# A change to a kernel

A Trainium2 kernel in raw Bass. Each change is traced through the code before it is run; then its result is given, and at the end why.

## The inputs

From the reference program:

~~~python
D_MODEL = 1024
BATCH = 1
SEQ = 1024
DEPTH = 2
DEC_BATCH = 8
DEC_SEQ = 8
PAST_LEN = 8192
PAGE_SIZE = 128
N_HEADS = 8
QK_NOPE = 128
QK_ROPE = 64
V_DIM = 128
Q_LORA = 512
KV_LORA = 256
ROPE_THETA = 10000.0
Q_BLOCK = 128
ATTN_GATE = N_HEADS * V_DIM
ATTN_IN = Q_LORA + KV_LORA + QK_ROPE + ATTN_GATE
SM_SCALE = 1.0 / math.sqrt(QK_NOPE + QK_ROPE)
NEG_INF = -1e30
LRU_WIDTH = D_MODEL
LRU_BLOCKS = 4
LRU_BW = LRU_WIDTH // LRU_BLOCKS
CONV_W = 4
LRU_C = 8.0
NORM_EPS = 1e-6
N_ATTN = (DEPTH + 1) // 2
N_REC = DEPTH // 2
kernel_name = "hybrid_mla_rglru_adaln_decode_step"
~~~

The reference program's inputs, by name, type and shape:

~~~text
x_prompt: float32 [1, 1024, 1024]
x_sample: float32 [8, 8, 1024]
c_prompt: float32 [1, 1024]
c_sample: float32 [8, 1024]
cache_ckv: float32 [1, 640, 128, 256]
cache_kpe: float32 [1, 640, 128, 64]
page_table: int32 [8, 64]
state_conv: float32 [1, 8, 3, 1024]
state_h: float32 [1, 8, 1024]
norm_g: float32 [2, 1024]
w_ada: float32 [2, 1024, 3072]
b_ada: float32 [2, 3072]
final_g: float32 [1024]
a_w_in: float32 [1, 1024, 1856]
a_g_q: float32 [1, 512]
a_w_qb: float32 [1, 512, 1536]
a_g_kv: float32 [1, 256]
a_w_uk: float32 [1, 256, 8, 128]
a_w_uv: float32 [1, 256, 8, 128]
a_w_o: float32 [1, 1024, 1024]
r_w_in: float32 [1, 1024, 2048]
r_conv_w: float32 [1, 4, 1024]
r_conv_b: float32 [1, 1024]
r_w_a: float32 [1, 4, 256, 256]
r_b_a: float32 [1, 4, 256]
r_w_x: float32 [1, 4, 256, 256]
r_b_x: float32 [1, 4, 256]
r_lam: float32 [1, 1024]
r_w_o: float32 [1, 1024, 1024]
~~~

## The kernel

This version passes the check below. Parts that the changes do not touch are left out, as marked.

~~~python
import math
from contextlib import ExitStack
import numpy as np
import concourse.bass as bass
import concourse.mybir as mybir
from concourse.alu_op_type import AluOpType as ALU
ACT = mybir.ActivationFunctionType
AX = mybir.AxisListType
F32, F32R, BF16, I32 = mybir.dt.float32, mybir.dt.float32r, mybir.dt.bfloat16, mybir.dt.int32
ds = bass.ds
P = 128
D = 1024
KC = D // P
NP, NB, NTOK = 1024, 8, 8
NS = NB * NTOK
T = NP + NS
# ... lines 17 to 33 left out
    def __init__(self, eng, sem, base=0):
        self.eng, self.sem, self.base, self.n = eng, sem, base, 0
# ... lines 36 to 48 left out
    pe.matmul(out, w_hi, x_hi, start=start, stop=False)
    pe.matmul(out, w_hi, x_lo, start=False, stop=False)
    return pe.matmul(out, w_lo, x_hi, start=False, stop=stop)
# ... lines 52 to 67 left out
def first_modulation(nc, bank, io, k, u_T, xn_T, c_T, w):
    NF = 4
    with ExitStack() as ctx:
        sb = lambda name, shape, dt=F32: ctx.enter_context(nc.sbuf_tensor(name, shape, dt))
        sem = k["semaphore"]
# ... lines 73 to 85 left out
        w_hi_d, w_lo_d = sem("first_w_hi"), sem("first_w_lo")
# ... lines 87 to 97 left out
        with nc.Block() as block:
# ... lines 99 to 128 left out
            def _(pool):
                for b in range(2):
                    pool.wait_ge(w_hi_d, b + 1)
                    pool.tensor_tensor(w["lo"][:, b, :, :], w["raw"][:, b, :, :], w["hi"][:, b, :, :].bitcast(F32), ALU.subtract
                                       ).then_inc(w_lo_d, 1)
            @block.scalar
            def _(act):
# ... lines 136 to 141 left out
                def keep(t):
                    b, n = t % 2, n_rows(t)
                    act.wait_ge(x_turned, t + 1)
                    act.activation(xn_T[:, :, t * P:t * P + n],
                                   bank[:, 4 + 2 * b:6 + 2 * b, :].rearrange("p a (c n) -> p (a c) n", n=P)[:, :, 0:n],
                                   ACT.Copy).then_inc(x_out, 1)
# ... lines 148 to 158 left out
                for b in range(2):
                    act.wait_ge(w_in[b], 16)
                    act.activation(w["hi"][:, b, :, :], w["raw"][:, b, :, :], ACT.Copy).then_inc(w_hi_d, 1)
            @block.vector
            def _(dve):
# ... lines 164 to 166 left out
                def normalise(t):
                    n = n_rows(t)
                    dve.wait_ge(sq_done, t + 1)
                    dve.tensor_scalar(stat[0:n, t, 1:2], stat[0:n, t, 0:1], 1.0 / D, EPS, ALU.mult, ALU.add).then_inc(ms_done, 1)
# ... lines 171 to 174 left out
                def keep(f):
                    dve.wait_ge(part_done, f + 1)
                    dve.tensor_copy(mod_raw[:, f, :], bank[:, f % 2, :]).then_inc(part_out, 1)
# ... lines 178 to 223 left out
def first_projection(nc, bank, io, k, u_T, a, arena, c_T, w, outs):
    N, NF, NBUF = len(IN0_ORDER), 8, 3
    ADA = (4, 5, 10, 11, 6, 7, 8, 9)
    with ExitStack() as ctx:
        sb = lambda n, shape, dt=F32: ctx.enter_context(nc.sbuf_tensor(n, shape, dt))
        sem = k["semaphore"]
        x_hi, x_lo = sb("in0_x_hi", [P, KC, T], F32R), sb("in0_x_lo", [P, KC, T], F32R)
        w_raw, w_hi, w_lo = w["raw"], w["hi"], w["lo"]
# ... lines 232 to 236 left out
        part = lambda at, n: arena[:, at:at + n]
# ... lines 238 to 258 left out
        with nc.Block() as block:
            @block.sync
            def _(sp):
                def load(i):
# ... lines 263 to 265 left out
                    sp.dma_start(w_raw[:, i % 2, :, :], in0_weights(io, i)).then_inc(w_in[i % 2], 16)
# ... lines 267 to 271 left out
                def store(t):
# ... lines 273 to 289 left out
                sp.dma_start(bias_rows, io["b_ada"][1:2, 0:2 * D].rearrange("l (k p) -> (l k) p", p=P)).then_inc(bias_in, 16)
# ... lines 291 to 308 left out
            def _(act):
                def split(i):
                    act.wait_ge(w_in[i % 2], 16 * (i // 2))
                    act.wait_ge(u_done, i - 1)
                    act.activation(w_hi[:, i % 2, :, :], w_raw[:, i % 2, :, :], ACT.Copy).then_inc(w_hi_done, 1)
                def evacuate(i):
# ... lines 315 to 317 left out
                    act.activation(rows4(u_T[:, IN0_ORDER[i], :]), quarters(region(i % 2)),
                                   ACT.Silu if IN0_ORDER[i] >= Z_M else ACT.Copy).then_inc(u_out, 1)
# ... lines 320 to 324 left out
                def keep_rows(t, r, at):
# ... lines 326 to 329 left out
                    act.activation(rows_out[0:n, t % NBUF, :], region(r)[0:n, at, 0:KVL + ROPE], ACT.Copy).then_inc(rows_kept, 1)
                for kc in range(KC):
                    act.wait_ge(h_prompt, kc + 1)
                    act.wait_ge(h_sample, kc + 1)
                    act.activation(x_hi[:, kc, :], xn_T[:, kc, :], ACT.Copy).then_inc(hi_done, 1)
# ... lines 335 to 362 left out
            def _(dve):
# ... lines 364 to 372 left out
                def keep_ada(n, r):
# ... lines 374 to 377 left out
                    layer, col = ADA[n] // 6, 512 * (ADA[n] % 6 - 4)
                    dve.tensor_copy(k["gate_parts"][:, layer, col:col + 512], region(r)[:, 0, :]).then_inc(ada_out, 1)
# ... lines 380 to 382 left out
                    dve.tensor_tensor(gate, gate, gate_b[:, layer, col:col + 512], ALU.add).then_inc(gate_added, 1)
# ... lines 384 to 394 left out
                for kc in range(KC):
# ... lines 396 to 398 left out
                    dve.tensor_tensor(x_lo[:, kc, :], xn_T[:, kc, :], x_hi[:, kc, :].bitcast(F32), ALU.subtract).then_inc(lo_done, 1)
# ... lines 400 to 437 left out
            def _(pe):
# ... lines 439 to 462 left out
                def turn_rows(t, r, at):
                    n = n_rows(t)
                    cols = slice(P * t, P * t + n)
                    for c in range(VC):
                        pe.transpose(region(r)[0:n, at, P * c:P * c + P], u_T[:, QC + c, cols], k["ident"][:])
                    pe.transpose(region(r)[0:n, at, KVL:KVL + ROPE], kpe[0:ROPE, cols], k["ident"][0:ROPE, 0:ROPE]).then_inc(rows_turned, 1)
# ... lines 469 to 559 left out
def prompt_attention(nc, bank, io, k, u_T, a, g_mid):
    NPAIR, U, STEPS, GROUPS = H // 2, 9, 16, 24
    with ExitStack() as ctx:
        sb = lambda n, shape, dt=F32: ctx.enter_context(nc.sbuf_tensor(n, shape, dt))
        sem = k["semaphore"]
# ... lines 565 to 584 left out
        unit, a_ev, d_ev, qpe_zero = sem("unit"), sem("a_ev"), sem("d_ev"), sem("qpe_zero")
        s_done, rowmax, m_done, e_done, r_done, pn_done = (sem(n) for n in ("s_done", "rowmax", "m_done", "e_done", "r_done", "pn_done"))
        pt_ps, pt_sb, pv_done, o_out = (sem(n) for n in ("pt_ps", "pt_sb", "pv_done", "o_out"))
        spilled, last_spilled, qr_in, kpe_first = sem("spilled"), sem("last_spilled"), sem("qr_first"), sem("kpe_first")
# ... lines 589 to 594 left out
        with nc.Block() as block:
            @block.sync
            def _(sp):
# ... lines 598 to 605 left out
                def spill(z, spilled):
                    sp.dma_start(g_mid[ds(z, 2)].rearrange("c p t -> p c t"), u_T[:, ds(z + Z_M, 2), 0:NP]).then_inc(spilled, 16)
# ... lines 608 to 618 left out
                sp.wait_ge(spilled, 16 * (NPAIR - 1))
# ... lines 620 to 624 left out
            def _(pool):
                pool.wait_ge(spilled, 16 * (NPAIR - 1))
# ... lines 627 to 632 left out
            def _(act):
                act.activation(a["kpe_hh"][:], a["kpe"][:, 0:NP], ACT.Copy).then_inc(kpe_hi, 1)
                act.activation(a["kpe_s"], a["kpe"][:, NP:T], ACT.Copy).then_inc(kpe_hi, 1)
                with act.Fori(0, NPAIR) as pr:
                    act.wait_ge(unit, pr * U + 1)
                    act.activation(w_uk_T[:].rearrange("p h c -> p (h c)"), bank[:, 0, :], ACT.Copy).then_inc(a_ev, 1)
                    act.wait_ge(unit, pr * U + 2)
                    act.activation(rows4(pe_cos), quarters(region(1)), ACT.Copy).then_inc(a_ev, 1)
                    for h in range(2):
                        act.wait_ge(unit, pr * U + (3 + 2 * h))
                        act.activation(rows4(q_hi[:, h, :]), quarters(region(0)), ACT.Copy).then_inc(a_ev, 1)
                        act.activation(q_s[:, h, :], region(0)[:, 3, TQ - NS:TQ], ACT.Copy).then_inc(a_ev, 1)
                    act.wait_ge(d_ev, pr * D_N + 4)
                    act.activation(pe_hi[:], pe_rot[:, 0:NP], ACT.Copy).then_inc(a_ev, 1)
                    act.activation(q_stack[0:ROPE, 0, :], pe_rot[0:ROPE, 0:NP], ACT.Copy).then_inc(a_ev, 1)
                    act.activation(q_stack[0:ROPE, 1, :], pe_rot[ROPE:P, 0:NP], ACT.Copy).then_inc(a_ev, 1)
                    act.wait_ge(unit, pr * U + 6)
                    act.activation(v_all[:].rearrange("p (a b) n -> p a (b n)", a=4), region(1), ACT.Copy).then_inc(a_ev, 1)
                    for h in range(2):
                        act.wait_ge(unit, pr * U + (7 + h))
                        act.activation(rows4(k_hi[:, h, :]), region(h)[:, :, 0:256], ACT.Copy).then_inc(a_ev, 1)
# ... lines 654 to 678 left out
            def _(dve):
# ... lines 680 to 682 left out
                dve.tensor_tensor(a["kpe_ll"][:], a["kpe"][:, 0:NP], a["kpe_hh"][:].bitcast(F32), ALU.subtract).then_inc(kpe_lo, 1)
                with dve.Fori(0, NPAIR) as pr:
                    def low(u, a_n, out, ps, hi):
                        dve.wait_ge(a_ev, pr * A_N + a_n)
                        dve.tensor_tensor(out, ps, hi.bitcast(F32), ALU.subtract).then_inc(d_ev, 1)
# ... lines 688 to 695 left out
                    for h in range(2):
                        r = slice(ROPE * h, ROPE * h + ROPE)
                        dve.tensor_tensor(q_stack[ROPE:P, h, :], pe_rot[r, 0:NP], pe_hi[r, :].bitcast(F32), ALU.subtract).then_inc(d_ev, 1)
# ... lines 699 to 857 left out
def decode_attention(nc, bank, io, k, u_T, a, outs):
# ... lines 859 to 863 left out
    with ExitStack() as ctx:
        sb = lambda n, shape, dt=F32: ctx.enter_context(nc.sbuf_tensor(n, shape, dt))
        sem = k["semaphore"]
# ... lines 867 to 901 left out
        with nc.Block() as block:
            @block.sync
            def _(sp):
                sp.dma_start(ckv_new, outs[4][0].rearrange("b t c -> t b c")).then_inc(new_in, 16)
# ... lines 906 to 930 left out
            def _(act):
                for s in range(2):
                    half = slice(HALF * s, HALF * s + HALF)
                    act.activation(kpe_new[half, :, :], a["kpe_s"][half, :].rearrange("p (r s t) -> p r s t", s=2, t=NTOK)[:, :, s, :],
                                   ACT.Copy).then_inc(kpe_set, 1)
# ... lines 936 to 940 left out
                act.activation(p_newT, bank[0:NTOK, PT_BANK + 1, :], ACT.Copy).then_inc(new_tk, 1)
# ... lines 942 to 956 left out
                def keep(x, q):
                    act.wait_ge(pt_ps, 4 * x + q + 1)
                    if x:
                        act.wait_ge(v_quad, 4 * (x - 1) + q + 1)
                    act.activation(probT(q), bank[:, PT_BANK + q % 2, :], ACT.Copy).then_inc(pt_sb, 1)
# ... lines 962 to 974 left out
                act.activation(o_T[:, :, NB - 2:NB, :],
                               bank[:, O_BANK + 1, KVL:2 * KVL].rearrange("p (c b q) -> p c b q", c=VC, b=2), ACT.Copy).then_inc(o_kept, 1)
# ... lines 977 to 1050 left out
            def _(pe):
# ... lines 1052 to 1136 left out
                pe.wait_ge(wuv_in, 32)
                pe.wait_ge(o_kept, NPAIR)
                for h in range(H):
                    for c in range(VC):
# ... lines 1141 to 1154 stand in the diff
        gain = sb("gain", [P, D]) if final else None
        g_raw = free
        g_ld = [sem(f"g_ld{b}") for b in range(2)]
        g_of = lambda t, b, n: g_T[:, :, ds(t * P, n)] if spilled is None or n < P else g_raw[:, b, :].rearrange("p (c t) -> p c t", c=KC)
        st = sb("stat", [P, 2, 4])
        w_ld = [sem(f"w_ld{b}") for b in range(NRAW)]
# ... lines 1161 to 1163 left out
        w_hi_d, w_lo_d, g_hi_d, g_lo_d, gate_ps, gate_sb = (sem(n) for n in ("w_hi_d", "w_lo_d", "g_hi_d", "g_lo_d", "gate_ps", "gate_sb"))
        y_done, gated, added, sq_d, ms_d, std_d, rstd_d, xn_d, turned, kept = (
            sem(n) for n in ("y_done", "gated", "added", "sq_d", "ms_d", "std_d", "rstd_d", "xn_d", "turned", "kept"))
# ... lines 1167 to 1173 left out
        def early(t):
            return isinstance(t, int) and t < 2
        with nc.Block() as block:
            @block.sync
            def _(sp):
# ... lines 1179 to 1187 stand in the diff
                    if c == 1 and final:
                        sp.dma_start(gain[:], io["final_g"].rearrange("(o d) -> o d", o=1).broadcast_to([P, D])).then_inc(gain_in, 16)
                def tile(t, b, n, half):
                    if not early(t):
                        sp.wait_ge(added, t - 1)
                    sp.dma_start(x_in[0:n, b, :], residual(t)).then_inc(x_ld[b], 16)
                def save(t, b, n, half):
                    sp.wait_ge(rstd_d if final else added, t + 1)
                    if final:
                        sp.wait_ge(kept, t + 1)
                    sp.dma_start(then["store"](t) if final else then["scratch"](t), (x_n if final else x_new)[0:n, b, :]
# ... lines 1199 to 1201 left out
                with sp.Fori(0, 3) as i:
                    for b in range(2):
                        if spilled is not None:
# ... lines 1205 to 1215 left out
            def _(pool):
                def tile(t, b, n, half):
                    pool.wait_ge(x_ld[b], half * 16 + 16)
                    pool.wait_ge(gated, t + 1)
# ... lines 1220 to 1222 left out
            def _(act):
                def high(t, b, n):
                    if not early(t):
                        act.wait_ge(y_done, t - 1)
# ... lines 1227 to 1238 stand in the diff
                def normalise(t, b, n):
                    act.wait_ge(added, t + 1)
                    if not early(t) and final:
                        act.wait_ge(stored[b], (t - b) * 8)
                    if not early(t) and not final:
# ... lines 1244 to 1246 left out
                    act.activation(x_n[0:n, b, :], x_new[0:n, b, :], ACT.Square, accum_out=st[0:n, b, 0:1]).then_inc(sq_d, 1)
# ... lines 1248 to 1252 left out
                    act.activation(x_n[0:n, b, :], x_new[0:n, b, :], ACT.Copy, scale=st[0:n, b, 3:4]).then_inc(xn_d, 1)
                def keep(t, b, n):
                    if not final:
                        act.wait_ge(turned, t + 1)
                        act.activation(then["xn_T"][:, :, ds(t * P, n)],
                                       bank[:, 4 + 2 * b:6 + 2 * b, :].rearrange("p a (c n) -> p (a c) n", n=P)[:, :, 0:n],
                                       ACT.Copy).then_inc(kept, 1)
                def tile(t, b):
                    normalise(t, b, P)
                    high(t + 2, b, P)
                    keep(t, b, P)
# ... lines 1264 to 1269 left out
                high(NT - 1, 0, NS)
                keep(NT - 3, 0, P)
                for t, n in ((NT - 2, P), (NT - 1, NS)):
                    normalise(t, t % 2, n)
                    keep(t, t % 2, n)
            @block.vector
            def _(dve):
                def low(t, b, n):
# ... lines 1278 to 1288 stand in the diff
                def finish(t, b, n, decode):
                    dve.wait_ge(y_done, t + 1)
                    if not early(t):
                        dve.wait_ge(xn_d, t - 1)
                        dve.wait_ge(added, t - 1)
                        if not final:
                            dve.wait_ge(stored[b], (t - b) * 8)
                    dve.tensor_tensor(x_new[0:n, b, :].rearrange("p (a n) -> p a n", a=2), bank[0:n, 2 * b:2 * b + 2, :],
                                      gates[0:n, decode, :].rearrange("p (a n) -> p a n", a=2), ALU.mult).then_inc(gated, 1)
                    dve.wait_ge(sq_d, t + 1)
                    dve.tensor_scalar(st[0:n, b, 1:2], st[0:n, b, 0:1], 1.0 / D, EPS, ALU.mult, ALU.add).then_inc(ms_d, 1)
                    dve.wait_ge(std_d, t + 1)
                    dve.reciprocal(st[0:n, b, 3:4], st[0:n, b, 2:3]).then_inc(rstd_d, 1)
                    if final:
# ... lines 1303 to 1313 left out
                low(NT - 1, 0, NS)
# ... lines 1315 to 1317 left out
            def _(pe):
                for n in range(2):
                    cols = slice(512 * n, 512 * n + 512)
                    pe.matmul(bank[:, 4 + n, :], k["sel_p"][:], k["gate_parts"][:, layer, cols], start=True, stop=True)
                    mm = pe.matmul(bank[0:NS, 6 + n, :], k["sel_s"][:], k["gate_parts"][:, layer, cols], start=True, stop=True)
                mm.then_inc(gate_ps, 1)
                def products(t, b, n):
                    pe.wait_ge(g_lo_d, t + 1)
# ... lines 1326 to 1337 stand in the diff
                        return
                    pe.wait_ge(xn_d, t + 1)
                    if early(t):
                        pe.wait_ge(gate_sb, 2)
# ... lines 1342 to 1350 left out
                with pe.Fori(1, NT // 2) as i:
                    for b in range(2):
                        products(i * 2 + b, b, P)
                        turn(i * 2 if b else i * 2 - 1, 1 - b, P)
# ... lines 1355 to 1361 stand in the diff
    SPLIT_X = {x_(2): 0, x_(4): 1, x_(6): 2, z_(0): 3}
    ROOTS = {x_(4): 0, x_(6): 1, z_(0): 2, z_(2): 3}
    SLOT, count = {}, 0
    for unit in ORDER:
        SLOT[unit] = count
        count += 4 if unit[0] == "g" else 1
    of_weights = lambda i: x_(i) if i < KC else z_(i - KC)
    weights_of = lambda unit: unit[1] + (KC if unit[0] == "z" else 0)
    region = lambda s: bank[:, 4 * (s % 2):4 * (s % 2) + 4, :]
    xn_T, feat = u_T[:, 0:KC, :], k["feat"]
    with ExitStack() as ctx:
        sb = lambda n, shape, dt=F32: ctx.enter_context(nc.sbuf_tensor(f"lru_{n}", shape, dt))
        sem = lambda n: k["semaphore"](f"lru_{n}")
# ... lines 1375 to 1382 stand in the diff
        xs = lambda m: u_T[:, 8 + m % 2, :]
        gw_raw = lambda n: u_T[:, 10 + n % 2, 0:D].rearrange("p (g c f) -> p g c f", g=2, c=2)
        r_t, s_t = u_T[:, 12:14, :], u_T[:, 14:16, :]
        hist_rows = u_T[0:32, 13, 0:D]
        w_raw = lambda i: u_T[:, 14, 0:D].rearrange("p (c f) -> p c f", c=KC) if i == 1 else w_own[:]
        rows_out = a_t[0:36, 0, 0:D]
        hist_in, hist_ps, hist_sb, act_rate, dve_rate, rate_done = (
            sem(n) for n in ("hist_in", "hist_ps", "hist_sb", "act_rate", "dve_rate", "rate_done"))
        h_scaled, h_sample, h_prompt, hi_done, lo_done = (sem(n) for n in ("h_scaled", "h_sample", "h_prompt", "hi_done", "lo_done"))
        w_first, w_in, w_hi_d, w_lo_d = sem("w_first"), sem("w_in"), sem("w_hi_d"), sem("w_lo_d")
        gw_in = [sem(f"gw_in{b}") for b in range(2)]
        gw_hi_d, gw_lo_d, xc_hi_d, xc_lo_d, conv_own = (sem(n) for n in ("gw_hi_d", "gw_lo_d", "xc_hi_d", "xc_lo_d", "conv_own"))
# ... lines 1395 to 1400 stand in the diff
        block_over = lambda n: SCAN_OPS * (n + 1)
        with nc.Block() as block:
            @block.sync
            def _(sp):
                def load(i):
                    if i >= 2:
                        before = 0 if i == 2 else i - 1
                        sp.wait_ge(w_hi_d, before + 1)
                        sp.wait_ge(w_lo_d, before + 1)
                    sp.dma_start(w_raw(i), io["r_w_in"][0].rearrange("(k p) f -> p k f", p=P)[:, :, i * P:i * P + P]
# ... lines 1411 to 1420 left out
                sp.dma_start(hist_rows[24:32, :], io["state_h"][0]).then_inc(hist_in, 16)
                load_gates(0)
                load_gates(1)
                for i in range(2, 2 * KC):
# ... lines 1425 to 1435 stand in the diff
                    seq = lambda t: t[:, 1, kc, 1:9].unsqueeze(2).broadcast_to([P, NB, NTOK])
                    rows = xn_T[:, kc, NP:T].rearrange("p (b t) -> p b t", t=NTOK)
                    pool.tensor_tensor(rows, rows, seq(k["gs"]), ALU.mult).then_inc(h_scaled, 1)
                    pool.wait_ge(h_scaled, kc + 1)
                    pool.tensor_tensor(rows, rows, seq(k["shift"]), ALU.add).then_inc(h_sample, 1)
                for c in range(KC - 1):
                    pool.wait_ge(scan_own, block_over(c // 2))
                    pool.wait_ge(slot_out, SLOT[z_(c)] + 1)
                    pool.tensor_tensor(u_T[:, c, :], u_T[:, c, :], u_T[:, KC + c, :], ALU.mult).then_inc(gated, 1)
            @block.scalar
            def _(act):
                def split(i):
# ... lines 1448 to 1451 left out
                    if i >= 2:
                        act.wait_ge(slot_done, SLOT[of_weights(i - 2)] + 1)
                    act.activation(w_hi[:, i % 2, :, :], w_raw(i), ACT.Copy).then_inc(w_hi_d, 1)
                def evacuate(unit):
                    kind, n = unit
                    act.wait_ge(slot_done, SLOT[unit] + 1)
# ... lines 1458 to 1461 left out
                    else:
# ... lines 1463 to 1466 left out
                        else:
                            act.wait_ge(scan_own, block_over(NBLK - 1))
                        out = u_T[:, KC + n, :]
                    act.activation(rows4(out), quarters(region(SLOT[unit])), ACT.Copy if kind == "x" else ACT.Silu).then_inc(slot_out, 1)
                def high(n):
                    act.wait_ge(conv_own, CONV_OPS * (2 * n + 2))
                    if n:
                        act.wait_ge(slot_done, SLOT[g_(n - 1)] + 4)
                    for c in range(2):
                        act.activation(xc_hi[:, c, :], u_T[:, 2 * n + c, :], ACT.Copy).then_inc(xc_hi_d, 1)
                    act.wait_ge(gw_in[n % 2], 32 * (n // 2 + 1))
                    act.activation(gw_hi[:], gw_raw(n), ACT.Copy).then_inc(gw_hi_d, 1)
                def sigmoids(n):
                    for c in range(2):
                        ch, s = 2 * n + c, SLOT[g_(n)] + 2 * c
                        act.wait_ge(slot_done, s + 1)
                        if n:
                            act.wait_ge(scan_own, times_root(ch - 2))
                        act.activation(rows4(r_t[:, c, :]), quarters(region(s)), ACT.Sigmoid, bias=feat[:, F_BA + ch:F_BA + ch + 1]
                                       ).then_inc(slot_out, 1)
                        act.wait_ge(slot_done, s + 2)
                        if n:
                            act.wait_ge(v_d, ch - 1)
                        act.activation(rows4(s_t[:, c, :]), quarters(region(s + 1)), ACT.Sigmoid, bias=feat[:, F_BX + ch:F_BX + ch + 1]
                                       ).then_inc(slot_out, 1)
                def powers(n):
                    if n == 0:
                        act.wait_ge(rate_done, 1)
                    for c in range(2):
                        ch = 2 * n + c
                        act.wait_ge(slot_out, SLOT[g_(n)] + 2 * c + 1)
                        if n:
                            act.wait_ge(scan_own, scanned(ch - 2))
                        act.activation(a_t[:, c, :], r_t[:, c, :], ACT.Exp, scale=rate[:, ch:ch + 1]).then_inc(a_d, 1)
                        act.activation(r_t[:, c, :], r_t[:, c, :], ACT.Tanh, scale=rate[:, ch:ch + 1]).then_inc(th_d, 1)
                        act.wait_ge(a_d, ch + 1)
                        act.wait_ge(ix_d, ch + 1)
                        act.activation(s_t[:, c, :], a_t[:, c, :], ACT.Square).then_inc(sq_d, 1)
                def roots(n):
                    for c in range(2):
                        act.wait_ge(v_d, 2 * n + c + 1)
                        act.activation(r_t[:, c, :], r_t[:, c, :], ACT.Sqrt, scale=-1.0).then_inc(sqrt_d, 1)
                split(0)
                for kc in range(KC):
                    act.wait_ge(h_prompt, kc + 1)
                    act.wait_ge(h_sample, kc + 1)
                    act.activation(x_hi[:, kc, :], xn_T[:, kc, :], ACT.Copy).then_inc(hi_done, 1)
                    if kc == 1:
                        split(1)
                        act.wait_ge(hist_ps, 1)
                        act.activation(hist[:], bank[:, 7, 0:256].rearrange("p (c r) -> p c r", c=KC), ACT.Copy).then_inc(hist_sb, 1)
                act.wait_ge(dve_rate, 2)
                act.activation(t8[:, 1, :], t8[:, 0, :], ACT.Exp, scale=-1.0).then_inc(act_rate, 1)
                for unit in ORDER:
# ... lines 1521 to 1524 left out
                    evacuate(unit)
                    if weights_of(unit) + 2 < 2 * KC:
                        split(weights_of(unit) + 2)
                    if unit in SPLIT_X:
# ... lines 1529 to 1534 stand in the diff
            @block.vector
            def _(dve):
                scan = Chain(dve, scan_own)
                def affine(kc):
                    dve.tensor_scalar(xn_T[:, kc, 0:NP], xn_T[:, kc, 0:NP], k["gs"][:, 1, kc, 0:1], k["shift"][:, 1, kc, 0:1],
                                      ALU.mult, ALU.add).then_inc(h_prompt, 1)
                def split(i):
                    dve.wait_ge(w_hi_d, i + 1)
                    if i >= 2:
                        dve.wait_ge(slot_done, SLOT[of_weights(i - 2)] + 1)
                    dve.tensor_tensor(w_lo[:, i % 2, :, :], w_raw(i), w_hi[:, i % 2, :, :].bitcast(F32), ALU.subtract).then_inc(w_lo_d, 1)
                def conv(ch):
                    own = Chain(dve, conv_own, ch * CONV_OPS)
                    x, out = xs(ch), u_T[:, ch, :]
                    out_s = out[:, NP:T].rearrange("p (b t) -> p b t", t=NTOK)
                    tap = lambda w: feat[:, F_CW + 8 * w + ch:F_CW + 8 * w + ch + 1]
                    dve.wait_ge(slot_out, SLOT[x_(ch)] + 1)
# ... lines 1552 to 1563 left out
                def low(n):
                    for c in range(2):
                        dve.wait_ge(xc_hi_d, 2 * n + c + 1)
                        dve.tensor_tensor(xc_lo[:, c, :], u_T[:, 2 * n + c, :], xc_hi[:, c, :].bitcast(F32), ALU.subtract).then_inc(xc_lo_d, 1)
                    dve.wait_ge(gw_hi_d, n + 1)
                    dve.tensor_tensor(gw_lo[:], gw_raw(n), gw_hi[:].bitcast(F32), ALU.subtract).then_inc(gw_lo_d, 1)
                def inputs(n):
                    for c in range(2):
                        x = u_T[:, 2 * n + c, :]
                        dve.wait_ge(slot_out, SLOT[g_(n)] + 2 * c + 2)
                        dve.tensor_tensor(x, x, s_t[:, c, :], ALU.mult).then_inc(ix_d, 1)
                def expm1(n):
                    for c in range(2):
                        dve.wait_ge(th_d, 2 * n + c + 1)
                        dve.wait_ge(sq_d, 2 * n + c + 1)
                        dve.scalar_tensor_tensor(r_t[:, c, :], s_t[:, c, :], 1.0, r_t[:, c, :], ALU.add, ALU.mult).then_inc(v_d, 1)
                def recur(n):
                    two, base = slice(2 * n, 2 * n + 2), scan.n
                    first = lambda t: t[:, :, NP:T].rearrange("p c (b t) -> p c b t", t=NTOK)[:, :, :, 0:1].rearrange("p c b o -> p c (b o)")
                    for c in range(2):
                        dve.wait_ge(sqrt_d, 2 * n + c + 1)
# ... lines 1585 to 1598 left out
                for kc in range(KC):
# ... lines 1600 to 1602 left out
                    dve.tensor_tensor(x_lo[:, kc, :], xn_T[:, kc, :], x_hi[:, kc, :].bitcast(F32), ALU.subtract).then_inc(lo_done, 1)
# ... lines 1604 to 1607 left out
                for unit in ORDER:
# ... lines 1609 to 1615 left out
                    if unit == x_(2):
                        conv(2)
                        low(0)
                        continue
                    if unit in SPLIT_X:
                        low(SPLIT_X[unit])
                    if kind == "x":
# ... lines 1623 to 1628 stand in the diff
            def _(pe):
                def feature_block(unit, kc):
                    s, i = SLOT[unit], weights_of(unit)
                    for q in range(4):
                        rows = slice(TQ * q, TQ * q + TQ)
                        mm = split_matmul(pe, region(s)[:, q, 0:TQ], w_hi[:, i % 2, kc, :], w_lo[:, i % 2, kc, :],
                                          x_hi[:, kc, rows], x_lo[:, kc, rows], kc == 0, kc == KC - 1)
                    if kc == KC - 1:
                        mm.then_inc(slot_done, 1)
                def gates(n):
                    pe.wait_ge(gw_lo_d, n + 1)
                    pe.wait_ge(xc_lo_d, 2 * n + 2)
                    for m in range(2):
                        for g in range(2):
                            s = SLOT[g_(n)] + 2 * m + g
                            pe.wait_ge(slot_out, s - 1)
                            for q in range(4):
                                rows = slice(TQ * q, TQ * q + TQ)
                                for c in range(2):
                                    mm = split_matmul(pe, region(s)[:, q, 0:TQ], gw_hi[:, g, c, P * m:P * m + P], gw_lo[:, g, c, P * m:P * m + P],
                                                      xc_hi[:, c, rows], xc_lo[:, c, rows], c == 0, c == 1)
                            mm.then_inc(slot_done, 1)
# ... lines 1651 to 1655 left out
                pe.wait_ge(w_lo_d, 1)
                for kc in range(KC):
                    pe.wait_ge(lo_done, kc + 1)
                    feature_block(x_(0), kc)
                    if kc == 2:
                        pe.wait_ge(w_lo_d, 2)
# ... lines 1662 to 1666 left out
                for unit in ORDER[2:]:
# ... lines 1668 to 1670 left out
                    pe.wait_ge(w_lo_d, weights_of(unit) + 1)
                    pe.wait_ge(slot_out, SLOT[unit] - 1)
                    if unit == z_(7):
                        pe.wait_ge(rows_sb, 1)
                    for kc in range(KC):
                        feature_block(unit, kc)
                        if unit == z_(6) and kc == 3:
                            pe.wait_ge(slot_out, SLOT[z_(6)])
                            pe.wait_ge(scan_own, block_over(NBLK - 1))
# ... lines 1680 to 1682 left out
def build(nc, io, outs):
    with ExitStack() as ctx:
        sb = lambda name, shape, dt=F32: ctx.enter_context(nc.sbuf_tensor(name, shape, dt))
        bank = ctx.enter_context(nc.psum_tensor("bank", [P, 8, 512], F32))
# ... lines 1687 to 1691 left out
        def part_over():
            nc.clear_and_free_semaphores(list(in_use))
            nc.all_engine_barrier()
            in_use.clear()
        k["semaphore"] = semaphore
# ... lines 1697 to 1701 left out
        u_T = ctx.enter_context(nc.sbuf_tensor("u_T", [P, 2 * KC, T], F32))
        x_mid = nc.dram_tensor("x_mid", [T, D], F32).ap()
        g_mid = nc.dram_tensor("g_mid", [KC, P, NP], F32).ap()
        with ExitStack() as mla:
# ... lines 1706 to 1713 left out
            with ExitStack() as front:
                w = {n: front.enter_context(nc.sbuf_tensor("in0_w_" + n, [P, 2, KC, P], F32 if n == "raw" else F32R))
                     for n in ("raw", "hi", "lo")}
                c_T = u_T[:, 2 * KC - 1, T - 32 * KC:T].rearrange("p (k s) -> p k s", k=KC)
                first_modulation(nc, bank, io, k, u_T, arena[:, :].rearrange("p (c t) -> p c t", c=KC), c_T, w)
                part_over()
                first_projection(nc, bank, io, k, u_T, a, arena, c_T, w, outs)
                part_over()
# ... lines 1722 to 1724 left out
            with ExitStack() as prompt:
                keys = lambda n: prompt.enter_context(nc.sbuf_tensor(n, [P, NP], F32R))
                a["kpe_hh"], a["kpe_ll"] = keys("kpe_hh"), keys("kpe_ll")
                prompt_attention(nc, bank, io, k, u_T, a, g_mid)
                part_over()
            decode_attention(nc, bank, io, k, u_T, a, outs)
            part_over()
        def rows_of(prompt, decode):
            return lambda t: decode if isinstance(t, int) and t == NT - 1 else prompt[ds(t * P, P), :]
# ... lines 1734 to 1744 stand in the diff
          ("ident_b", (P, P), BF16), ("page_to_parts", (GP, P), F32), ("part_of_page", (P, 1), F32)]
def constants():
    bf16 = mybir.dt.np(BF16)
    c = {"ident": np.eye(P, dtype=np.float32), "ones": np.ones((P, P), np.float32)}
# ... lines 1749 to 1774 left out
    c.update(sel_sum=sel_sum, sel_p=sel_p, sel_s=sel_s, pair_swap=pair_swap, pe_dup=dup, pe_dup_swap=dup_swap)
# ... lines 1776 to 1779 left out
OUTS = [(1, NP, D), (NB, NTOK, D), (1, 1, NP, KVL), (1, 1, NP, ROPE), (1, NB, NTOK, KVL), (1, NB, NTOK, ROPE),
        (1, 1, CW - 1, D), (1, NB, CW - 1, D), (1, 1, D), (1, NB, D)]
def kernel(**inputs):
# ... lines 1783 to 1789 left out
    io = {n: nc.dram_tensor("in_" + n, a.shape, mybir.dt.from_np(a.dtype), kind="ExternalInput").ap()
          for n, a in arrays.items()}
    outs = [nc.dram_tensor(f"out_{i}", s, F32, kind="ExternalOutput").ap() for i, s in enumerate(OUTS)]
# ... lines 1793 to 1795 left out
~~~

## The check

Each version is built for the chip and then run in the instruction-level simulator with its race detector on. The run must end, and the outputs must be finite and agree with the reference within bounds. A version can fail by a data race, a semaphore race, a deadlock, NaN or inf, wrong values, a read of memory that it has not written, or a refusal by the build. The simulator fills memory that was never written with NaN and refuses most reads of bytes that still belong to an earlier tile.

## Change 1, to the kernel above

~~~diff
--- before.py
+++ after.py
@@ -1141,14 +1141,18 @@
                         mm = pe.matmul(bank[:, 0, NS * h:NS * h + NS], w_uv(c)[:, VD * h:VD * h + VD],
                                        o_T[:, c, :, NTOK * h:NTOK * h + NTOK], start=(c == 0), stop=(c == VC - 1))
                 mm.then_inc(v_done, 1)
-def output_projection(nc, bank, io, k, name, layer, weights, g_T, residual, then, free=None, spilled=None):
+def output_projection(nc, bank, io, k, name, layer, weights, g_T, residual, then, free=None, spilled=None, ready=None):
     final = "store" in then
     with ExitStack() as ctx:
         sb = lambda n, shape, dt=F32: ctx.enter_context(nc.sbuf_tensor(f"{name}_{n}", shape, dt))
         sem = lambda n: k["semaphore"](f"{name}_{n}")
         w_raw = free if final else sb("w_raw", [P, 3, D])
-        NRAW = KC if final else 3
-        w_hi, w_lo = sb("w_hi", [P, KC, D], F32R), sb("w_lo", [P, KC, D], F32R)
+        NRAW = KC - 1 if final else 3
+        raw = lambda c: w_raw[:, c % NRAW, :]
+        W0 = W_EARLY if final else 0
+        w_own = [sb(n, [P, KC - W0, D], F32R) for n in ("w_hi", "w_lo")]
+        w_part = lambda part, c: ready(part, c) if c < W0 else w_own[part][:, c - W0, :]
+        w_hi, w_lo = (lambda c: w_part(0, c)), (lambda c: w_part(1, c))
         g_hi, g_lo = sb("g_hi", [P, 2, KC, P], F32R), sb("g_lo", [P, 2, KC, P], F32R)
         gates = sb("gates", [P, 2, D])
         x_in, x_new, x_n = sb("x_in", [P, 2, D]), sb("x_new", [P, 2, D]), sb("x_n", [P, 2, D])
@@ -1179,9 +1183,10 @@
                 def load_g(t, b):
                     sp.dma_start(g_raw[:, b, :].rearrange("p (c t) -> p c t", c=KC), spilled[:, :, ds(t * P, P)].rearrange("c p t -> p c t")).then_inc(g_ld[b], 16)
                 for c in range(KC):
-                    if c >= NRAW:
-                        sp.wait_ge(w_lo_d, c - NRAW + 1)
-                    sp.dma_start(w_raw[:, c % NRAW, :], weights[P * c:P * c + P, :]).then_inc(w_ld[c % NRAW], 16)
+                    if not final:
+                        if c >= NRAW:
+                            sp.wait_ge(w_lo_d, c - NRAW + 1)
+                        sp.dma_start(w_raw[:, c % NRAW, :], weights[P * c:P * c + P, :]).then_inc(w_ld[c % NRAW], 16)
                     if c == 1 and spilled is not None:
                         for t in range(2):
                             load_g(t, t)
@@ -1227,12 +1232,15 @@
                     if spilled is not None and n == P:
                         act.wait_ge(g_ld[b], (t - b) * 8 + 16)
                     act.activation(g_hi[:, b, :, 0:n], g_of(t, b, n), ACT.Copy).then_inc(g_hi_d, 1)
-                for t in range(2):
+                for t in range(1 if final else 2):
                     high(t, t, P)
-                for c in range(KC):
-                    act.wait_ge(w_ld[c % NRAW], 16 * (c // NRAW + 1))
-                    act.activation(w_hi[:, c, :], w_raw[:, c % NRAW, :], ACT.Copy).then_inc(w_hi_d, 1)
-                    if c == 0:
+                for c in range(W0, KC):
+                    if not final:
+                        act.wait_ge(w_ld[c % NRAW], 16 * (c // NRAW + 1))
+                    act.activation(w_hi(c), raw(c), ACT.Copy).then_inc(w_hi_d, 1)
+                    if final and c == W0 + 1:
+                        high(1, 1, P)
+                    if c == (KC - 1 if final else 0):
                         act.wait_ge(gate_ps, 1)
                         act.activation(gates[:, 0, :], bank[:, 4:6, :].rearrange("p a n -> p (a n)"), ACT.Copy).then_inc(gate_sb, 1)
                         act.activation(gates[0:NS, 1, :], bank[0:NS, 6:8, :].rearrange("p a n -> p (a n)"), ACT.Copy).then_inc(gate_sb, 1)
@@ -1278,11 +1286,13 @@
                     dve.wait_ge(g_hi_d, t + 1)
                     dve.tensor_tensor(g_lo[:, b, :, 0:n], g_of(t, b, n), g_hi[:, b, :, 0:n].bitcast(F32), ALU.subtract
                                       ).then_inc(g_lo_d, 1)
-                for t in range(2):
+                for t in range(1 if final else 2):
                     low(t, t, P)
-                for c in range(KC):
-                    dve.wait_ge(w_hi_d, c + 1)
-                    dve.tensor_tensor(w_lo[:, c, :], w_raw[:, c % NRAW, :], w_hi[:, c, :].bitcast(F32), ALU.subtract).then_inc(w_lo_d, 1)
+                for c in range(W0, KC):
+                    dve.wait_ge(w_hi_d, c - W0 + 1)
+                    dve.tensor_tensor(w_lo(c), raw(c), w_hi(c).bitcast(F32), ALU.subtract).then_inc(w_lo_d, 1)
+                    if final and c == W0 + 1:
+                        low(1, 1, P)
                 dve.wait_ge(gate_sb, 2)
                 if final:
                     dve.wait_ge(gain_in, 16)
@@ -1326,12 +1336,12 @@
                     if not early(t):
                         pe.wait_ge(gated, t - 1)
                     for c in range(KC):
-                        if isinstance(t, int) and t == 0:
-                            pe.wait_ge(w_lo_d, c + 1)
+                        if isinstance(t, int) and t == 0 and c >= W0:
+                            pe.wait_ge(w_lo_d, c - W0 + 1)
                         for f in range(2):
                             cols = slice(512 * f, 512 * f + 512)
                             mm = split_matmul(pe, bank[0:n, 2 * b + f, :], g_hi[:, b, c, 0:n], g_lo[:, b, c, 0:n],
-                                              w_hi[:, c, cols], w_lo[:, c, cols], c == 0, c == KC - 1)
+                                              w_hi(c)[:, cols], w_lo(c)[:, cols], c == 0, c == KC - 1)
                     mm.then_inc(y_done, 1)
                 def turn(t, b, n):
                     if final:
@@ -1355,7 +1365,12 @@
                 products(NT - 1, 0, NS)
                 turn(NT - 2, 1, P)
                 turn(NT - 1, 0, NS)
-def recurrent_layer(nc, bank, io, k, u_T, outs):
+W_EARLY = 3
+def early_weights(e):
+    def of(part, c):
+        return e["xc"][part][:, c, 0:D] if c < 2 else e["gw"][part][:, :, :, :].rearrange("p g c f -> p (g c f)")
+    return of
+def recurrent_layer(nc, bank, io, k, u_T, outs, e):
     NBLK, CONV_OPS, SCAN_OPS = KC // 2, 11, 9
     x_, z_, g_ = (lambda n: ("x", n)), (lambda n: ("z", n)), (lambda n: ("g", n))
     ORDER = [x_(0), x_(1), x_(2), x_(3), g_(0), x_(4), x_(5), g_(1), x_(6), x_(7), g_(2), z_(0), z_(1), g_(3)] + [z_(j) for j in range(2, KC)]
@@ -1375,8 +1390,9 @@
         x_hi, x_lo = sb("x_hi", [P, KC, T], F32R), sb("x_lo", [P, KC, T], F32R)
         w_own = sb("w_raw", [P, KC, P])
         w_hi, w_lo = sb("w_hi", [P, 2, KC, P], F32R), sb("w_lo", [P, 2, KC, P], F32R)
-        gw_hi, gw_lo = sb("gw_hi", [P, 2, 2, 2 * P], F32R), sb("gw_lo", [P, 2, 2, 2 * P], F32R)
-        xc_hi, xc_lo = sb("xc_hi", [P, 2, T], F32R), sb("xc_lo", [P, 2, T], F32R)
+        (xc_hi, xc_lo), (gw_hi, gw_lo) = e["xc"], e["gw"]
+        wo_early = early_weights(e)
+        wo_raw = lambda c: u_T[:, KC + c % (KC - 1), 0:D]
         a_t = sb("a", [P, 2, T])
         hist, last, rate = sb("hist", [P, KC, 32]), sb("last", [P, KC, 36]), sb("rate", [P, KC])
         pad, t8, h0a = sb("pad", [P, NB, CW - 1 + NTOK]), sb("t8", [P, 6, KC]), sb("h0a", [P, 2, NB])
@@ -1395,6 +1411,8 @@
         slot_done, slot_out = sem("slot_done"), sem("slot_out")
         ix_d, a_d, th_d, sq_d, v_d, sqrt_d, scan_own, gated = (
             sem(n) for n in ("ix_d", "a_d", "th_d", "sq_d", "v_d", "sqrt_d", "scan_own", "gated"))
+        wo_in, wo_hi_d, wo_lo_d = [sem(f"wo_in{c}") for c in range(W_EARLY)], sem("wo_hi_d"), sem("wo_lo_d")
+        wo_later = sem("wo_later")
         rows_ps, rows_sb, rows_stored = sem("rows_ps"), sem("rows_sb"), sem("rows_stored")
         times_root = lambda c: SCAN_OPS * (c // 2) + c % 2 + 1
         scanned = lambda c: SCAN_OPS * (c // 2) + 5 + c % 2 + 1
@@ -1425,11 +1443,22 @@
                     load(i)
                     if i in (6, 8):
                         load_gates(i // 2 - 1)
+                def load_out(c):
+                    if c < KC - 1:
+                        sp.wait_ge(gated, c + 1)
+                    else:
+                        sp.wait_ge(wo_lo_d, 1)
+                    sp.dma_start(wo_raw(c), io["r_w_o"][0, P * c:P * c + P, :]).then_inc(wo_in[c] if c < W_EARLY else wo_later, 16)
+                for c in range(5):
+                    load_out(c)
                 sp.wait_ge(rows_sb, 1)
                 for out, rows in ((outs[6][0, 0], slice(0, 3)), (outs[7][0].rearrange("b w d -> (b w) d"), slice(3, 27)),
                                   (outs[8][0], slice(27, 28)), (outs[9][0], slice(28, 36))):
                     sp.dma_start(out, rows_out[rows, :]).then_inc(rows_stored, 16)
+                for c in (5, 7, 6):
+                    load_out(c)
                 sp.wait_ge(rows_stored, 64)
+                sp.wait_ge(wo_later, 16 * (KC - W_EARLY))
             @block.gpsimd
             def _(pool):
                 for kc in range(KC):
@@ -1529,6 +1558,11 @@
                         high(SPLIT_X[unit])
                     if unit in ROOTS:
                         roots(ROOTS[unit])
+                    if unit == z_(4):
+                        act.wait_ge(slot_done, SLOT[g_(NBLK - 1)] + 4)
+                        for c in range(W_EARLY):
+                            act.wait_ge(wo_in[c], 16)
+                            act.activation(wo_early(0, c), wo_raw(c), ACT.Copy).then_inc(wo_hi_d, 1)
                     if unit == z_(5):
                         act.wait_ge(rows_ps, 1)
                         act.activation(rows_out, region(SLOT[z_(7)])[0:36, 0:2, :].rearrange("p a n -> p (a n)"), ACT.Copy).then_inc(rows_sb, 1)
@@ -1623,6 +1657,10 @@
                         conv(n)
                     if unit in ROOTS:
                         recur(ROOTS[unit])
+                    if unit == z_(4):
+                        for c in range(W_EARLY):
+                            dve.wait_ge(wo_hi_d, c + 1)
+                            dve.tensor_tensor(wo_early(1, c), wo_raw(c), wo_early(0, c).bitcast(F32), ALU.subtract).then_inc(wo_lo_d, 1)
                 dve.wait_ge(slot_out, SLOT[z_(7)] + 1)
                 dve.tensor_tensor(u_T[:, 7, :], u_T[:, 7, :], u_T[:, 15, :], ALU.mult).then_inc(gated, 1)
             @block.tensor
@@ -1734,11 +1772,15 @@
         output_projection(nc, bank, io, k, "out0", 0, io["a_w_o"][0], u_T[:, Z_M:N_M, :], rows_of(io["x_prompt"], io["x_sample"]),
                           {"scratch": rows_of(x_mid, x_mid[NP:T, :]), "xn_T": u_T[:, 0:KC, :]}, free=u_T[:, N_M - 2:N_M, 0:NP], spilled=g_mid)
         part_over()
-        recurrent_layer(nc, bank, io, k, u_T, outs)
-        part_over()
-        output_projection(nc, bank, io, k, "out1", 1, io["r_w_o"][0], u_T[:, 0:KC, :], rows_of(x_mid, x_mid[NP:T, :]),
-                          {"store": rows_of(outs[0][0], outs[1].rearrange("b t d -> (b t) d"))},
-                          free=u_T[:, KC:2 * KC, 0:D])
+        with ExitStack() as held:
+            keep = lambda n, shape: held.enter_context(nc.sbuf_tensor(n, shape, F32R))
+            e = {"xc": (keep("xc_hi", [P, 2, T]), keep("xc_lo", [P, 2, T])),
+                 "gw": (keep("gw_hi", [P, 2, 2, 2 * P]), keep("gw_lo", [P, 2, 2, 2 * P]))}
+            recurrent_layer(nc, bank, io, k, u_T, outs, e)
+            part_over()
+            output_projection(nc, bank, io, k, "out1", 1, None, u_T[:, 0:KC, :], rows_of(x_mid, x_mid[NP:T, :]),
+                              {"store": rows_of(outs[0][0], outs[1].rearrange("b t d -> (b t) d"))},
+                              free=u_T[:, KC:2 * KC, 0:D], ready=early_weights(e))
 CONSTS = [("ident", (P, P), F32), ("sel_sum", (P, 16), F32), ("sel_p", (P, P), F32), ("sel_s", (P, NS), F32),
           ("pair_swap", (P, P), F32), ("pe_dup", (ROPE, P), F32), ("pe_dup_swap", (ROPE, P), F32), ("ones", (P, P), F32),
           ("mask", (P, P), BF16), ("mask_new", (P, NTOK), F32),
~~~

### Trace

1. The diff, hunk by hunk.
 - `output_projection` gains `ready`. In the final call NRAW becomes 7 and W0 becomes 3, own w_hi/w_lo hold 5 chunks, and chunks 0 to 2 come from `ready`.
 - SP issues no weight loads in the final call.
 - ACT and DVE split c = 3..7, move tile 1's split behind c = 4, and move the gates' copy behind c = 7.
 - PE waits on w_lo_d only for c >= 3.
 - `recurrent_layer` takes xc and gw from `e`, and adds wo_raw, wo_in[3], wo_hi_d, wo_lo_d and wo_later.
 - SP gains `load_out` in the order 0..4, row stores, 5, 7, 6, and a final wait.
 - ACT and DVE split chunks 0 to 2 at z_(4).
 - `build` holds xc and gw across both calls.

2. Addresses. `wo_raw = lambda c: u_T[:, KC + c % (KC - 1), 0:D]` gives rows 8..14 for c = 0..6 and row 8 for c = 7. In the projection `free` is rows 8..15 and `raw(c)` is `w_raw[:, c % 7, :]`, so c = 3, 4, 5, 6, 7 read rows 11, 12, 13, 14, 8. The two agree.

3. Early storage. Chunks 0 and 1 use `[:, c, 0:D]` of a [P,2,1088] tensor. Chunk 2 flattens 2*2*256 = 1024 elements. Both are F32R written by ACT and DVE, as the old w_hi and w_lo were. `weights=None` is indexed only under `if not final`. Names and shapes fit.

4. Space in the second projection. The old weight pair took 2*8*4096 = 65536 bytes. Now it is 2*5*4096 = 40960 plus xc 17408 plus gw 8192, together 66560. Growth is 1024 bytes. out0 still allocates 65536 + 12288 for its weights with no gain tensor (4096), so it is the larger. The recurrent layer holds the same bytes as before.

5. Are xc and gw still being read when chunks overwrite them? ACT first does `act.wait_ge(slot_done, SLOT[g_(NBLK - 1)] + 4)`, the last matmul of gates(3). That matmul waited for gw_lo_d = 4 and xc_lo_d = 8, so DVE's reads of xc_hi and gw_hi are also past. DVE's low-part writes wait for wo_hi_d = c + 1, behind the same point. Closed for all three chunks.

6. Does z_(4) deadlock? SP reaches load_out(0) after load(15), which waits for w_hi_d and w_lo_d = 15, that is split(14). ACT issues split(14) after evacuating z_(4), since weights_of is 12, and before the new waits. The new waits need loads 0..2 and gated = 3; Pool's c = 2 needs slot_out of z_(2) and block 1's scan, both earlier. DVE's place for split(14) is in left-out lines 1609 to 1615; the printed new block is at the end of the unit. Load 4 needs z_(4) evacuated, which is done. Rows are then copied by ACT at z_(5). Loads 5 and 6 need z_(5) and z_(6). No cycle appears.

7. Row 8 is used twice. load_out(7) waits `wo_lo_d` >= 1. DVE's subtraction for chunk 0 read row 8 after ACT's wo_hi_d = 1, so both readers are finished. The order 5, 7, 6 does not alter this.

8. The handover. Loads 3..7 are five DMAs on wo_later, and `16 * (KC - W_EARLY)` = 80 is their full sum, so no partial count is used. Chunks 0..2 each have their own semaphore, waited at 16. The Trainium skill's DMA page says that only the full increment means all data landed; this is met. `part_over` has a barrier before the projection reads.

9. Projection counts. ACT gives w_hi_d 1..5 for c = 3..7; DVE waits c - 2, so 1 and 5 at the ends; PE waits w_lo_d 1..5. `high(1)` follows c = 4 on ACT and `low(1)` follows c = 4 on DVE, giving g_hi_d = 2 before g_lo_d = 2. ACT's gate copy needs gate_ps, issued first on PE into banks 4 to 7, while products(0) uses banks 0 and 1. DVE waits gate_sb = 2 only after its own five splits. This closes.

10. The guard on rows 8..14. load_out(c) for c < 7 waits `gated` >= c + 1, meant as the c-th Pool multiply, which reads `u_T[:, KC + c, :]`. Who increments gated? Pool does so for `range(KC - 1)`, seven times. DVE does too: after `dve.wait_ge(slot_out, SLOT[z_(7)] + 1)` it multiplies row 15 and does `.then_inc(gated, 1)`. The total is 8, from two engines.

11. Is the DVE increment ordered after SP's waits? For c = 0..2, yes: ACT waits wo_in[c] at z_(4), before it evacuates z_(7), and DVE waits that evacuation. For c = 3..6 no printed wait leads from the load to z_(7): rows_sb comes from ACT, and nothing waits on wo_later except SP.

12. Is it ordered after Pool's seventh increment? Pool c = 6 waits for slot_out of z_(6). The DVE wait is on slot_out of z_(7), made by ACT alone. No printed wait makes ACT, PE or DVE wait for Pool's c = 6. With Pool at 6 and DVE adding one, gated is 7 and load_out(6) may write row 14 while Pool still reads it. Likewise gated >= 5 can be met by Pool's 4 plus DVE's 1. In usual timing the z_(7) matmuls take longer than one Pool multiply, so the values likely come out right, but the order is not enforced. ACT's left-out lines 1463 to 1466 could hold a wait; the printed ones show only scan_own.

13. Weighing. Buffers, counts, space and progress close. The remaining fault is that the newly added waits on `gated` can be met by increments of two unordered engines. The DVE increment is unordered with the SP wait on every schedule, whereas the overlap on row 14 needs a slow Pool. The semaphore finding therefore ranks first, the data race second. The forecast is a semaphore race on `gated`, with some chance that the run passes if the detector judges only the schedule it sees.

Verdict before the run: it fails with a semaphore race (chance of passing: 32 in 100).

### Result

The version failed with a semaphore race.

~~~text
SemaphoreRace: DVE (I-9175) increments semaphore 131:lru_gated from 7 to 8 and is not ordered after SP (I-8469)'s wait for it >= 4, which can be met by Pool (I-8522) (incremented it to 4) and also by this update: on hardware the wait may pass after either.
~~~

## Trying a fix

Steps 10 to 12 found this: DVE's closing increment takes `lru_gated` from 7 to 8 and is unordered with SP's wait for at least 4 (load_out(3)), for which Pool supplied the 4. A repair must order that increment after Pool's seventh, which covers every `gated` wait.

~~~diff
--- before.py
+++ after.py
@@ -1663,4 +1663,5 @@
                             dve.tensor_tensor(wo_early(1, c), wo_raw(c), wo_early(0, c).bitcast(F32), ALU.subtract).then_inc(wo_lo_d, 1)
                 dve.wait_ge(slot_out, SLOT[z_(7)] + 1)
+                dve.wait_ge(gated, KC - 1)
                 dve.tensor_tensor(u_T[:, 7, :], u_T[:, 7, :], u_T[:, 15, :], ALU.mult).then_inc(gated, 1)
             @block.tensor
~~~

Only Pool can now bring `gated` to 7, and DVE's increment follows all seven, so SP's waits for 1 to 7 count Pool alone. The total stays 8, and no space is added. Pool's last multiply needs the evacuation of z_(6) and the last scan block, neither of which waits for DVE's closing multiply, so no cycle appears. The remaining risk is a second fault in the projection or in a left-out line that the race hid. Chance of passing: 85 in 100.

The patched version passed the check.

The pass confirms that the wait orders DVE's increment after Pool's seven, and that it brings no deadlock in the simulated run; it was not run on a chip. The patch cures the fault. It gives up the overlap of DVE's closing multiply with Pool's last one. The sentence before the patch that a repair "must" order the increment after Pool's seventh is too strict: giving DVE's closing multiply a semaphore of its own would also do. Dropping DVE's `.then_inc(gated, 1)` is another place to mend, since no printed line waits for the eighth count, but left-out lines could.

## Why change 1 failed

For a wait for at least a count, an increment that it did not count, and that could meet it in place of one that it counted, is safe only when it is ordered after the wait, or after the increments that the wait counted. DVE's increment was ordered neither after SP's wait for 4 nor after Pool's fourth increment, so that wait could be met by DVE in place of Pool.

Before the change both engines also incremented `gated` in `recurrent_layer`, but no printed line there waited on it.

A chip could be harmed: by the code, `load_out(6)` may write row 14 under Pool's read. That schedule was not run.

The trace in hindsight. The forecast of the verdict was right, and by the real cause. Steps 10 to 12 decided it: seven increments by Pool plus one by DVE, with loads 0 to 2 ordered through `wo_in` and the loads from c = 3 not. Step 6 left DVE's place for split(14) to left-out lines, and step 12 left room for a wait in left-out ACT lines; its "usual timing" remark is a guess. The result settles that no left-out wait ordered DVE's increment after SP's wait for 4, nor after Pool's fourth increment. The passing run raised no deadlock or space fault, as steps 4 and 6 had argued. The possible overwrite of row 14 is closed in the patched version, where DVE adds to `gated` only after Pool's seventh increment.

To carry over. When a change adds a wait on a semaphore, list every engine that increments it, and check that each increment not meant for the wait is ordered after the wait or after the increments that it counts, for each loop value separately.
